# A change to a kernel

A Trainium2 kernel in raw Bass. Each change is traced through the code before it is run; then its result is given, and at the end why.

## The inputs

From the reference program:

~~~python
D_MODEL = 1024
BATCH = 1
SEQ = 256
DEPTH = 2
DEC_BATCH = 8
DEC_SEQ = 8
PAST_LEN = 2048
PAGE_SIZE = 128
MIX_WIDTH = D_MODEL
A_WIDTH = MIX_WIDTH // 2
B_WIDTH = MIX_WIDTH - A_WIDTH
CHUNK_A = 128
A_HEADS = 4
A_HEAD_DIM = A_WIDTH // A_HEADS
B_EXPAND = 128
B_HEADS = B_WIDTH // B_EXPAND
B_DK = B_EXPAND
B_DV = B_WIDTH // B_HEADS
B_QK = B_HEADS * B_DK
CHUNK_B = 64
IN_COLS = 2 * A_WIDTH + 2 * B_QK + 2 * B_WIDTH
SPLITS = [A_WIDTH, 2 * A_WIDTH, 2 * A_WIDTH + B_QK, 2 * A_WIDTH + 2 * B_QK, 2 * A_WIDTH + 2 * B_QK + B_WIDTH]
D_FF = 2816
N_EXPERTS = 8
TOP_K = 2
N_DENSE = (DEPTH + 1) // 2
N_MOE = DEPTH // 2
ALPHA = (2.0 * DEPTH) ** 0.25
BETA = (8.0 * DEPTH) ** -0.25
LN_EPS = 1e-5
RMS_EPS = 1e-6
kernel_name = "hymba_gmlp_hgrn2_deepnorm_adaln_moe_step"
_drawn_inputs = setup_inputs
def setup_inputs(seed: int = 0) -> dict:
    key = jax.random.key(seed)
    ks = jax.random.split(key, 32)
    def nrm(k, shape, scale):
        return jax.random.normal(k, shape, jnp.float32) * scale
    d = D_MODEL
    gate_offset = jnp.concatenate([jnp.zeros((2 * d,), jnp.float32), jnp.ones((d,), jnp.float32),
                                   jnp.zeros((2 * d,), jnp.float32), jnp.ones((d,), jnp.float32)])
    return {
        'x_prompt': nrm(ks[0], (BATCH, SEQ, d), 1.0),
        'x_sample': nrm(ks[1], (DEC_BATCH, DEC_SEQ, d), 1.0),
        'state_hgrn': nrm(ks[2], (DEPTH, DEC_BATCH, B_HEADS, B_DK, B_DV), 0.5),
        'c_prompt': nrm(ks[3], (BATCH, d), 1.0),
        'c_sample': nrm(ks[4], (DEC_BATCH, d), 1.0),
        'w_ada': nrm(ks[5], (DEPTH, d, 6 * d), 0.2 * d ** -0.5),
        'b_ada': nrm(ks[6], (DEPTH, 6 * d), 0.02) + gate_offset,
        'w_in': nrm(ks[7], (DEPTH, d, IN_COLS), d ** -0.5),
        'w_out': nrm(ks[8], (DEPTH, MIX_WIDTH, d), BETA * MIX_WIDTH ** -0.5),
        'a_ln_w': 1.0 + nrm(ks[9], (DEPTH, A_WIDTH), 0.02),
        'a_ln_b': nrm(ks[10], (DEPTH, A_WIDTH), 0.02),
        'a_ws': nrm(ks[11], (DEPTH, A_HEADS, CHUNK_A, CHUNK_A), CHUNK_A ** -0.5),
        'a_bs': 1.0 + nrm(ks[12], (DEPTH, A_HEADS, CHUNK_A), 0.02),
        'lb_logits': nrm(ks[13], (DEPTH, B_QK), 0.5),
        'b_norm_w': 1.0 + nrm(ks[14], (DEPTH, B_DV), 0.02),
        'ln1_w': 1.0 + nrm(ks[15], (DEPTH, d), 0.02),
        'ln1_b': nrm(ks[16], (DEPTH, d), 0.02),
        'ln2_w': 1.0 + nrm(ks[17], (DEPTH, d), 0.02),
        'ln2_b': nrm(ks[18], (DEPTH, d), 0.02),
        'w_ff_gate': nrm(ks[19], (N_DENSE, d, D_FF), d ** -0.5),
        'w_ff_up': nrm(ks[20], (N_DENSE, d, D_FF), d ** -0.5),
        'w_ff_down': nrm(ks[21], (N_DENSE, D_FF, d), BETA * D_FF ** -0.5),
        'w_router': nrm(ks[22], (N_MOE, d, N_EXPERTS), d ** -0.5),
        'e_gate': nrm(ks[23], (N_MOE, N_EXPERTS, d, D_FF), d ** -0.5),
        'e_up': nrm(ks[24], (N_MOE, N_EXPERTS, d, D_FF), d ** -0.5),
        'e_down': nrm(ks[25], (N_MOE, N_EXPERTS, D_FF, d), BETA * D_FF ** -0.5),
    }
def setup_inputs(seed=0):
    import zlib
    import numpy as np
    out = dict(_drawn_inputs(seed))
    spreads = {}
    factors = {'a_ln_w': 8.018, 'a_ln_b': 8.204, 'a_bs': 4.836, 'b_norm_w': 6.038}
    for name, (base, spread) in spreads.items():
        noise = np.random.default_rng([zlib.crc32(name.encode()), seed]).standard_normal(out[name].shape)
        drawn = base * np.exp(spread * noise) if base else spread * noise
        out[name] = __import__('jax').numpy.asarray(drawn.astype(out[name].dtype))
    for name, factor in factors.items():
        out[name] = (out[name] * factor).astype(out[name].dtype)
    return out
~~~

## The kernel

This version passes the check below. Parts that the changes do not touch are left out, as marked.

~~~python
from contextlib import ExitStack
import concourse.bass as bass
from concourse import mybir
ALU = mybir.AluOpType
ACT = mybir.ActivationFunctionType
AX = mybir.AxisListType
F32 = mybir.dt.float32
F32R = mybir.dt.float32r
I32 = mybir.dt.int32
P = 128
class Signal:
    def __init__(self, sem, per=1, base=0):
        self.sem, self.per, self.base = sem, per, base
    def at(self, turn, i=0):
        return turn * self.per + (self.base + i + 1)
def hybrid_trunk(nc, x_prompt, x_sample, state_hgrn, c_prompt, c_sample, w_ada, b_ada, w_in, w_out,
# ... lines 17 to 19 left out
    D = x_prompt.shape[2]
    TP = x_prompt.shape[1]
    NB, DS = x_sample.shape[0], x_sample.shape[1]
    TS = NB * DS
    T = TP + TS
    DEPTH = w_ada.shape[0]
    KD = D // P
# ... lines 27 to 33 left out
    NC = 1 + NB
# ... lines 35 to 40 left out
    CW = 256
    SLOT = KD * CW
    NFC = DFF // CW
    LEVELS = [64, 32, 16, 8, 4, 2, 1]
    NL = len(LEVELS) + 1
    DIAG, FINAL = 0, NL - 1
    assert TP == 2 * P and D == NFC * 0 + KD * P and DEPTH == 2 and DFF % CW == 0 and DS == 8
    WIN_ORDER = [6, 7, 4, 5, 8, 9, 2, 3, 0, 1, 10, 11]
    ADA_A = 2 * KD * P // CW
    NADA = 6 * D // CW
    NWIN = len(WIN_ORDER)
    NWO = D // CW
    RAW, SPL = 4, 3
# ... lines 54 to 61 left out
    for e in range(NE):
        for b in range(NEB):
            MOE_ORDER += [(e, "gate", b, i) for i in range(parts[b])]
# ... lines 65 to 75 left out
    split_keys = [("win", 0, c) for c in WIN_ORDER] + [("wout", 0, c) for c in range(NWO)]
    split_keys += [(k, 0, c) for k, c in FFN_ORDER]
    split_keys += [("win", 1, c) for c in WIN_ORDER] + [("wout", 1, c) for c in range(NWO)]
    split_index = {key: i for i, key in enumerate(split_keys)}
    NSPLIT = len(split_keys)
    NALL = DEPTH * NADA
# ... lines 82 to 93 stand in the diff
        n += cnt_
    assert n == NEARLY
    order = [("ada", i) for i in range(8)] + [("w", 0), ("w", 1), ("ada", 8)]
    order += [("w", 2), ("ada", 9), ("w", 3), ("ada", 10), ("ada", 11)]
    a = ADA_A + 4
    for w in range(NWIN - 2):
        n = sum(c for (v, _), c in GROUPS.items() if v == w + 2)
# ... lines 101 to 112 stand in the diff
    for key in order:
        if key[1] < (NWIN if key[0] == "w" else NEARLY):
            s = key[1] % 2 if key[0] == "w" else 2 + key[1] % 4
        else:
            s, ring = ring % RAW, ring + 1
# ... lines 118 to 121 left out
    RAW_USES = times[:RAW]
    MOE_RAW0 = ring
    assert NR % SPL == 0 and NR % RAW == 0 and all(w % CW == 0 for _, w in EB)
    with ExitStack() as ctx:
        def sb(name, shape, dt=F32, c=ctx):
            return c.enter_context(nc.sbuf_tensor(name, shape, dt))
        def signal(name, per=1, base=0):
            return Signal(ctx.enter_context(nc.semaphore(name)), per, base)
        raw = sb("raw_ring", [P, RAW, SLOT])
# ... lines 131 to 133 left out
        ident = sb("ident", [P, P])
        ones = sb("ones", [P, P])
# ... lines 136 to 151 left out
        nmean = wide[:, 0:T]
# ... lines 153 to 213 left out
            before = sb("before", [P, P], c=c2)
# ... lines 215 to 237 left out
        banks = ctx.enter_context(nc.psum_tensor("bank", [P, 8, 512], F32))
        bank = [banks[:, i, :] for i in range(8)]
# ... lines 240 to 249 left out
        raw_in = [signal(f"raw_in{i}") for i in range(RAW + 2)]
        hi_ready = signal("hi_ready")
        lo_ready = signal("lo_ready")
# ... lines 253 to 259 stand in the diff
        act_link = signal("act_link")
# ... lines 261 to 275 left out
        D_ready = signal("D_ready", NL)
        E_ready = signal("E_ready", NL)
# ... lines 278 to 322 left out
        stat_act = signal("stat_act", 2 * 5)
# ... lines 324 to 336 left out
        rt_mm = signal("rt_mm")
# ... lines 338 to 378 left out
        TQ = T // 4
        LN_SUM = 1.0 / (32.0 * D)
        QUARTER_SUMS, MEAN_SUMS, ROOT_ROWS = range(3)
        SUMS_COPIED, MEAN_SQUARED, ROOTED, MEAN_COPIED, ROOT_COPIED = range(5)
# ... lines 383 to 407 left out
            return tiled((e_gate if kind == "gate" else e_up)[0, e])[:, k0:k0 + nk, c0:c0 + w]
# ... lines 409 to 418 left out
        def _(sp):
# ... lines 420 to 427 left out
            sp.dma_start(crow[1:NC, :], c_sample).then_inc(crow_in.sem, 16)
# ... lines 429 to 440 left out
            def expert_load(i, before_it):
                e, kind, b, part = MOE_ORDER[i]
                s = moe_raw(i)
                if before_it is None:
                    sp.wait_ge(ada_used.sem, NALL - RAW + i + 1)
                else:
                    sp.wait_ge(lo_ready.sem, before_it)
# ... lines 448 to 457 left out
            for n, (half, t) in enumerate((half, t) for half in range(2) for t in range(NT)):
                t0, nt = TILES[t]
                cols = slice(D // 2 * half, D // 2 * (half + 1))
                if n < RAW:
                    sp.wait_ge(raw_in[n].sem, rounds * (16 * NR // RAW) + 16 * (RAW_USES[n] + 1))
# ... lines 463 to 467 left out
        def _(pool):
# ... lines 469 to 509 left out
            for l in range(DEPTH):
# ... lines 511 to 528 left out
                if l == 0:
                    pool.wait_ge(ada_used.sem, NEARLY)
# ... lines 531 to 534 left out
                pool.wait_ge(lvl_done.sem, lvl_done.at(l, NL - 1))
# ... lines 536 to 573 left out
        def chunk_end(key):
            kind, l, c = key
            if kind == "win":
                w = WIN_ORDER.index(c)
                tiles = sum(NT if WIN_ORDER[v] // 2 in (1, 4) else 2 for v in range(w + 1))
# ... lines 579 to 581 left out
            if kind == "gate":
                return g_mm.sem, g_mm.at(c, 1)
            if kind == "up":
                return u_mm.sem, u_mm.at(c, 1)
            return d_mm.sem, d_mm.at(c, KD - 1)
# ... lines 587 to 595 stand in the diff
            return (0, 7, 3, 4)[f] if p == 0 else 0
        def score_rows(i, t):
# ... lines 598 to 609 left out
        def _(pe):
# ... lines 611 to 619 left out
            def ada(i, turn=True):
                w = slot_as(loaded(pe, ("ada", i)), "ada")
# ... lines 622 to 628 stand in the diff
                b = bank[ada_bank(p)]
                for kk in range(KD // 2):
                    for g in range(4):
                        last = pe.matmul(b[32 * g:32 * g + 32, 0:P], cT[:, KD // 2 * half + kk, :], w[:, kk, g * P:(g + 1) * P],
                                         start=(half == 0 and kk == 0), stop=(half == 1 and kk == KD // 2 - 1))
                last.then_inc(ada_used.sem, 1)
                if turn and half == 1 and p - adas[0] == 1:
                    ada_turn()
# ... lines 637 to 643 stand in the diff
                    ada(i)
            def split_chunk(key):
                i = split_index[key]
# ... lines 647 to 652 left out
            def win_first(l):
                parts_ = [(split_chunk(("win", l, WIN_ORDER[w])), w, m) for w in range(2) for m in range(2)]
                for kk in range(KD):
                    if kk % 2 == 0:
                        pe.wait_ge(h_lo.sem, h_lo.at(l, kk // 2))
                    for (wh, wl), w, m in parts_:
                        cols = slice(m * P, (m + 1) * P)
                        last = split_mm(bank[1 + 2 * w + m][:, 0:T], act_hi[:, kk, :], act_lo[:, kk, :],
                                        wh[:, kk, cols], wl[:, kk, cols], kk == 0, kk == KD - 1)
# ... lines 662 to 668 stand in the diff
            def win(l, w):
                wh, wl = split_chunk(("win", l, WIN_ORDER[w]))
                tok = WIN_ORDER[w] // 2 in (1, 4)
                for m in range(NT if tok else 2):
# ... lines 673 to 676 left out
                    for kk in range(KD):
                        if tok and m == 2:
                            if kk:
                                pe.matmul(b[0:TS, 0:CW], act_hi[:, kk, TP:T], wl[:, kk, :], start=False, stop=False)
                            last = pe.matmul(b[:, 0:CW], stack_r[:, kk, :], wh[:, kk, :], start=(kk == 0), stop=(kk == KD - 1))
                            if kk == 0:
                                pe.matmul(b[0:TS, 0:CW], act_hi[:, kk, TP:T], wl[:, kk, :], start=False, stop=False)
                        elif tok:
                            t0, n = TILES[m]
                            last = split_mm(b[0:n, 0:CW], act_hi[:, kk, t0:t0 + n], act_lo[:, kk, t0:t0 + n],
# ... lines 687 to 712 left out
            def shift(l, i):
                pe.wait_ge(z_ready.sem, z_ready.at(l, KD * i))
                pe.matmul(sum_banks(i)[0][:, 0:T], ones[:], xT[:, 0, :], start=True, stop=True).then_inc(sh_mm.sem, 1)
            def pair_sums(l, i, m):
                a = sum_banks(i)[0]
                if m == 0:
                    pe.wait_ge(sh_ready.sem, sh_ready.at(l, i))
                pe.wait_ge(dev_ready.sem, dev_ready.at(l, KD * i + m + 1))
                pe.wait_ge(sq_ready.sem, sq_ready.at(l, KD * i + m + 1))
                first, end = m == 0, m == KD - 2
                for j in range(2):
                    pe.matmul(a[32 * j:32 * j + 32, 0:T], ones[:, 0:32], xT[:, m + j, :], start=first, stop=end)
                for j in range(2):
                    last = pe.matmul(a[64 + 32 * j:96 + 32 * j, 0:T], ones[:, 0:32], lnx[:, j, :], start=first, stop=end)
                    last.then_inc(sq_used.sem, 1)
            def statistics(l, i):
                a, b = sum_banks(i)
                pe.wait_ge(stat_act.sem, stat_act.at(l, 5 * i + SUMS_COPIED))
                for c, rs in ((a, slice(0, 64)), (b, slice(64, 128))):
                    for j in range(4):
                        last = pe.matmul(c[32 * j:32 * j + 32, 0:TQ], ones[rs, 0:32], lnx[rs, 0, TQ * j:TQ * (j + 1)],
                                         start=True, stop=True)
                last.then_inc(stat_mm.sem, 1)
                pe.matmul(bank[3][:, 0:T], ones[0:64, :], lnx[0:64, 0, :], start=True, stop=True).then_inc(stat_mm.sem, 1)
            def spread_root(l, i):
                pe.wait_ge(stat_act.sem, stat_act.at(l, 5 * i + MEAN_COPIED))
# ... lines 739 to 747 stand in the diff
                    pe.wait_ge(x_in.sem, 16 * 2)
                if n >= 2:
                    pe.wait_ge(first_read.sem, n)
                for kk in range(4):
                    f0 = (4 * (n % 2) + kk) * P
                    last = pe.transpose(bank[1 + n % 2][:, kk * nt:(kk + 1) * nt], xtok[0:nt, t, f0:f0 + P],
                                        ident[0:nt, 0:nt])
# ... lines 755 to 757 left out
            for kk in range(KD):
                last = pe.transpose(bank[3][:, kk * NC:(kk + 1) * NC], crow[:, kk * P:(kk + 1) * P], ident[0:NC, 0:NC])
            last.then_inc(first_T.sem, 1)
            pe.wait_ge(first_read.sem, 1)
            for i in range(ADA_A):
                ada(i)
# ... lines 764 to 766 left out
                if i == 5:
                    pe.wait_ge(rows_in.sem, 16 * NROWS)
                    for l in range(DEPTH):
                        last = pe.transpose(bank[4][:, l * NV:(l + 1) * NV], vrow[:, l, :], ident[0:NV, 0:NV])
                    last.then_inc(first_T.sem, 1)
            ada_turn()
            for l in range(DEPTH):
                for w in range(NWIN):
                    if w == 0:
                        win_first(l)
                    elif w > 1:
                        win(l, w)
# ... lines 779 to 785 stand in the diff
                    if w == 4:
# ... lines 787 to 795 left out
                def mixing(t):
                    n = VTILES[t][2]
                    pe.wait_ge(vn_ready.sem, vn_ready.at(l, t))
# ... lines 799 to 805 stand in the diff
                    for h in range(H):
# ... lines 807 to 809 left out
                def turn_keys(t):
                    _, t0, n = VTILES[t]
                    pe.wait_ge(kd_scaled.sem, kd_scaled.at(l))
                    pe.wait_ge(P_read.sem, P_read.at(l, NL - 1))
                    for h in range(H):
                        last = pe.transpose(bank[3 + t][0:n, h * P:(h + 1) * P], k[:, h, t0:t0 + n], ident[:])
# ... lines 816 to 898 left out
                for j in range(2, KD):
# ... lines 900 to 902 left out
                    if j % 2:
                        pair_sums(l, 0, j - 3)
# ... lines 905 to 915 stand in the diff
                    for kk in range(KD):
                        if kk % 2 == 0:
                            pe.wait_ge(h_lo.sem, h_lo.at(0, 4 + kk // 2))
                        for n, ((wh, wl), b, done) in enumerate(first):
                            cols = slice(n % 2 * P, (n % 2 + 1) * P)
                            last = split_mm(bank[b][:, 0:T], act_hi[:, kk, :], act_lo[:, kk, :], wh[:, kk, cols], wl[:, kk, cols],
# ... lines 922 to 928 stand in the diff
                        if kind == "down":
                            pe.wait_ge(a_lo.sem, a_lo.at(c))
                            for m in range(KD):
# ... lines 932 to 934 left out
                                elif i >= 3:
# ... lines 936 to 943 left out
                                if c == NFC - 1 and m == 6:
                                    pair_sums(l, 1, 0)
                            continue
                        done, read, b0 = (g_mm, g_read, 1) if kind == "gate" else (u_mm, a_ready, 3)
                        for m in range(2):
                            pe.wait_ge(read.sem, read.at(c - 1, m))
                            for kk in range(KD):
                                last = split_mm(bank[b0 + m][:, 0:T], act_hi[:, kk, :], act_lo[:, kk, :],
# ... lines 952 to 963 stand in the diff
                if i >= 4:
                    pe.wait_ge(h2_lo.sem, i - 3)
                for kk in range(4):
                    for r0, r1, t0 in rows_of[t]:
                        last = pe.matmul(bank[1 + i % 4][r0:r1, kk * P:(kk + 1) * P], hf[:, 4 * half + kk, t0:t0 + r1 - r0],
                                         ident[:], start=True, stop=True)
                last.then_inc(h2_T.sem, 1)
            for a in range(4):
                pe.wait_ge(hp_ready.sem, hp_ready.at(DEPTH - 1, 4 + a))
# ... lines 973 to 982 stand in the diff
            pe.wait_ge(rt_row.sem, 1)
            for t in range(NT):
                for r0, r1, t0 in rows_of[t]:
                    last = pe.matmul(bank[5][r0:r1, 384 + t * NE:384 + (t + 1) * NE], lgT[:, t0:t0 + r1 - r0], ident[0:NE, 0:NE],
                                     start=True, stop=True)
            last.then_inc(rt_T.sem, 1)
            def places():
                pe.wait_ge(sel_ready.sem, 1)
                pe.wait_ge(consts.sem, 3 + DEPTH)
                for t, t0, n in VTILES:
                    for u in range(t):
                        pe.matmul(bank[6][:, t * NE:(t + 1) * NE], ones[:], sel[:, u, :], start=(u == 0), stop=False)
# ... lines 995 to 997 left out
                for t, t0, n in VTILES:
                    last = pe.matmul(bank[6][:, NT * NE:(NT + 1) * NE], ones[0:n, :], sel[0:n, t, :],
# ... lines 1000 to 1048 left out
            def turn(rd, e, b):
# ... lines 1050 to 1175 left out
        def _(act):
# ... lines 1177 to 1182 left out
            def make_hi(upto):
                while done[0] <= min(upto, NSPLIT - 1):
# ... lines 1185 to 1188 left out
                    act.activation(w_hi[:, i % SPL, :], slot, ACT.Copy).then_inc(hi_ready.sem, 1)
                    done[0] += 1
            def ada_rows(i):
                p, half = divmod(i, 2)
                if half == 0:
                    return
                act.wait_ge(ada_used.sem, i + 1)
                if p:
                    act.wait_ge(ada_T.sem, p)
                act.activation(ada_wide, bank[ada_bank(p)][:, 0:P], ACT.Copy).then_inc(ada_row.sem, 1)
            def squares(l, i, m):
                if m == 0:
                    act.wait_ge(sh_mm.sem, sh_mm.at(l, i))
                    act.activation(lnx[:, 2, :], sum_banks(i)[0][:, 0:T], ACT.Copy, scale=1.0 / P).then_inc(sh_ready.sem, 1)
# ... lines 1203 to 1205 left out
                    act.wait_ge(sq_used.sem, sq_used.at(l, KD * i + m - 2))
# ... lines 1207 to 1212 stand in the diff
                act.activation(lnx[:, 2, 0:TQ], a[:, 0:TQ], ACT.Square, scale=LN_SUM).then_inc(stat_act.sem, 1)
                act.wait_ge(stat_dve.sem, stat_dve.at(l, 2 * i + VARIANCE))
# ... lines 1215 to 1222 stand in the diff
                act.activation(tok_hi[:, t, 512 * half:512 * half + 512], bank[1 + i % 4][:, :], ACT.Copy).then_inc(h2_hi.sem, 1)
            def modulated(l, i, out):
                sh, sc = 3 * KD * i, 3 * KD * i + KD
                for a in range(4):
                    if (l, i) == (0, 0):
                        act.wait_ge(mod_read.sem, mod_read.at(0, 0))
# ... lines 1229 to 1239 left out
                    if (l, i) != (DEPTH - 1, 1):
                        ks = slice(2 * a, 2 * a + 2)
                        act.wait_ge(hp_ready.sem, hp_ready.at(l, 4 * i + a))
                        act.wait_ge(hs_ready.sem, hs_ready.at(l, 4 * i + a))
# ... lines 1244 to 1251 stand in the diff
                    act.wait_ge(raw_in[s].sem, rd * (16 * NR // RAW) + 16 * (RAW_USES[s] + i // RAW + 1))
                    if i >= SPL:
                        act.wait_ge(w_used.sem, w_used.at(rd, i - SPL))
                    act.activation(w_hi[:, (NSPLIT + i) % SPL, :], raw[:, s, :], ACT.Copy).then_inc(hi_ready.sem, 1)
            act.wait_ge(crow_in.sem, 16 * 2)
            act.activation(crow[:], crow[:], ACT.Silu).then_inc(crow_silu.sem, 1)
            for i in range(6):
                ada_rows(i)
            act.wait_ge(vec_ready.sem, 1)
            act.activation(lt[:, 2:4, :], lt[:, 0:2, :], ACT.Exp).then_inc(lt_exp.sem, 1)
            ada_rows(6)
            ada_rows(7)
            make_hi(0)
            evs = [0]
            for l in range(DEPTH):
                modulated(l, 0, hmix)
# ... lines 1268 to 1275 stand in the diff
                    what, half = WIN_ORDER[w] // 2, WIN_ORDER[w] % 2
                    for i in [j for kk in range(KD) for j in group_ada.get((0, kk), [])] if (l, w) == (0, 0) else []:
                        ada_rows(i)
# ... lines 1279 to 1281 left out
                    if w == NWIN - 1:
                        act.wait_ge(D_ready.sem, D_ready.at(l, FINAL))
                        act.activation(D_[:], D_[:], ACT.Exp).then_inc(E_ready.sem, 1)
                    for m in range(NT if what in (1, 4) else 2):
# ... lines 1286 to 1288 left out
                        if what in (1, 4):
                            t0, n = TILES[m]
                            dst = (vtok if what == 1 else itok)[0:n, m, half * CW:(half + 1) * CW]
                            src, func = b[0:n, 0:CW], ACT.Gelu if what == 1 and m < 2 else ACT.Copy
# ... lines 1293 to 1309 left out
                    if w == 2:
                        act.wait_ge(ws_T.sem, ws_T.at(l, 0))
                        act.activation(wsT[:].rearrange("p h t -> p (h t)"), bank[7][:, :], ACT.Copy).then_inc(ws_read.sem, 1)
                    if w == 1:
                        act.wait_ge(h_lo.sem, h_lo.at(l, 3))
                        act.activation(stack_r[:, :, 0:TS], act_hi[:, :, TP:T], ACT.Copy)
                        act.activation(stack_r[:, :, TS:2 * TS], act_lo[:, :, TP:T], ACT.Copy).then_inc(h_hi.sem, 1)
# ... lines 1317 to 1327 left out
                    if w == 8:
                        act.wait_ge(bias_in.sem, 16 * (l + 1))
                        act.activation(bsr[:], ws[0:2], ACT.Copy, scale=-1.0).then_inc(bias_hi.sem, 1)
# ... lines 1331 to 1333 left out
                for t, t0, n in VTILES:
                    act.wait_ge(kd_T.sem, kd_T.at(l, t))
                    act.activation(kd[0:n, t, :], bank[3 + t][0:n, :], ACT.Copy).then_inc(kd_ready.sem, 1)
                act.wait_ge(sp_mm.sem, sp_mm.at(l, 0))
                act.activation(kdsp[:, NT * AW:SLOT], bank[6][:, :], ACT.Copy).then_inc(sp_ready.sem, 1)
                act.wait_ge(mx_read.sem, mx_read.at(l, 2))
                act.activation(act_hi[:, 0:H, :], ug[:, 0:H, :], ACT.Copy).then_inc(mix_hi.sem, 1)
# ... lines 1341 to 1350 left out
                def mixed(t):
                    _, t0, n = VTILES[t]
                    act.wait_ge(ob_ready.sem, ob_ready.at(l, t))
                    act.activation(act_hi[:, H:2 * H, t0:t0 + n], ug[:, H:2 * H, t0:t0 + n], ACT.Copy).then_inc(mix_hi.sem, 1)
# ... lines 1355 to 1379 left out
                deviation(l, 0)
# ... lines 1381 to 1388 stand in the diff
                        for m in range(2):
# ... lines 1390 to 1397 left out
                        act.activation(dT_hi[c % 2].rearrange("p j t -> p (j t)"), aa[:, :], ACT.Copy).then_inc(a_hi.sem, 1)
# ... lines 1399 to 1404 left out
            act.wait_ge(rt_mm.sem, 1)
            act.activation(lgT[:], bank[5][0:NE, 0:T], ACT.Copy).then_inc(rt_row.sem, 1)
# ... lines 1407 to 1418 left out
            act.activation(spread[0:TS, 2, P - TS:P], ident[0:TS, 0:TS], ACT.Copy).then_inc(spread_ready.sem, 1)
            def gathered(rd, p, f):
                act.wait_ge(gx_mm.sem, gx_mm.at(rd, NF * p + f))
                act.activation(xg_hi[p % 2][:, 2 * f:2 * f + 2, :].rearrange("p k s -> p (k s)"),
                               bank[gather_bank(p, f)][:, :], ACT.Copy).then_inc(xg_hi_ready.sem, 1)
# ... lines 1424 to 1433 left out
            def turned(rd, e, b):
# ... lines 1435 to 1439 left out
                act.activation(aT_hi[:].rearrange("p j s -> p (j s)")[:, 0:w], bank[7][:, 0:w], ACT.Copy).then_inc(ea_hi.sem, 1)
# ... lines 1441 to 1449 left out
            def experts(rd):
# ... lines 1451 to 1454 left out
                for e in range(NE):
# ... lines 1456 to 1468 left out
                    for b in range(1, NEB):
# ... lines 1470 to 1482 left out
                        if b == 2:
# ... lines 1484 to 1488 left out
                            act.activation(GT[:, TP:T], bank[0][:, 2 * MW + P - TS:2 * MW + P], ACT.Copy).then_inc(GT_read.sem, 1)
# ... lines 1490 to 1506 left out
            for n in POOL_OUT:
# ... lines 1508 to 1511 left out
                act.activation(xtok[0:nt, t, cols], xtok[0:nt, t, cols], ACT.Copy, scale=fmv[0:nt, t, 3:4]).then_inc(f_by_rs.sem, 1)
        @block.vector
        def _(dve):
# ... lines 1515 to 1547 left out
            def deviation(l, i):
                dve.wait_ge(dev_ready.sem, dev_ready.at(l, KD * i + KD - 1))
                dve.wait_ge(stat_act.sem, stat_act.at(l, 5 * i + MEAN_SQUARED))
# ... lines 1551 to 1553 left out
                dve.wait_ge(stat_act.sem, stat_act.at(l, 5 * i + ROOTED))
                dve.reciprocal(nmean[:, 0:TQ], nmean[:, 0:TQ]).then_inc(stat_dve.sem, 1)
                dve.wait_ge(stat_act.sem, stat_act.at(l, 5 * i + MEAN_COPIED))
                for a in range(2):
                    minus_mean(l, i, a)
                dve.wait_ge(stat_act.sem, stat_act.at(l, 5 * i + ROOT_COPIED))
            def normalise(l, i, a):
# ... lines 1561 to 1563 left out
                dve.tensor_tensor(xT[:, ks, :], xT[:, ks, :], quarter(nmean[:], a), ALU.mult).then_inc(xn_ready.sem, 1)
                dve.wait_ge(xn_ready.sem, xn_ready.at(l, 4 * i + a))
            def modulate(l, i, out):
# ... lines 1567 to 1597 left out
                                             lnA[:, src, w0 + KD + kk:w0 + KD + kk + 1], ALU.mult, ALU.add)
                last.then_inc(x_ready.sem, 1)
# ... lines 1600 to 1606 stand in the diff
                    return
                sc = 4 * KD if part else KD
                ins = dve.tensor_scalar(modT[:, sc:sc + KD, :], modT[:, sc:sc + KD, :], 1.0, None, ALU.add)
                if (l, part) != (0, 0):
                    link(ins)
                    src, w0 = (l, V_LN1W) if part else (l - 1, V_LN2W)
                    w, b = (vecT[:, src, w0 + KD * j:w0 + KD * (j + 1)].unsqueeze(2).to_broadcast([P, KD, NC]) for j in range(2))
# ... lines 1614 to 1617 left out
                ins.then_inc(mod_read.sem, 1)
                dve.wait_ge(mod_read.sem, mod_read.at(l, part))
            def add_gated(m, b, gt, ready, read):
                dve.scalar_tensor_tensor(xT[:, m, 0:TP], b[:, 0:TP], modT[:, gt + m, 0:1], xT[:, m, 0:TP], ALU.mult, ALU.add)
                tmp = nmean[:, m % 2 * TS:(m % 2 + 1) * TS]
                dve.tensor_tensor(tmp.rearrange("p (b s) -> p b s", s=DS), b[:, TP:T].rearrange("p (b s) -> p b s", s=DS),
# ... lines 1624 to 1650 stand in the diff
            link(dve.tensor_tensor(lt[:, 4, :], l0, l1, ALU.max))
            link(dve.tensor_tensor(lt[:, 0, :], l0, lt[:, 4, :], ALU.subtract))
# ... lines 1653 to 1662 left out
            link(dve.tensor_tensor(lbv[:, 0, 0, :], lt[:, 2, :], lt[:, 2, :], ALU.subtract))
# ... lines 1664 to 1671 stand in the diff
                def take(i):
# ... lines 1673 to 1676 left out
                    for t, t0, n in VTILES[:3 if small else 2]:
                        mask = (ident[0:n, 0:n] if i == DIAG else lvl_mask[0:n, i - 1, 0:n]).bitcast(I32)
# ... lines 1679 to 1681 left out
                for w in range(NWIN):
                    make_lo(min(base + w + 2, base + NWIN - 1))
# ... lines 1684 to 1691 stand in the diff
                        for h in range(H):
# ... lines 1693 to 1705 left out
                    if w == NWIN - 1:
                        dve.wait_ge(E_ready.sem, E_ready.at(l, FINAL))
                        dve.tensor_tensor(k[:], k[:], D_[:], ALU.mult).then_inc(kd_scaled.sem, 1)
                    if 5 <= w < 9:
                        dve.wait_ge(proj_read.sem, proj_read.at(l, 10 + NT * (w - 5)))
                        c = WIN_ORDER[w - 1]
                        rows = (vtok if c // 2 == 1 else itok)[0:TS, 2, c % 2 * CW:(c % 2 + 1) * CW]
                        dve.tensor_tensor(rows, rows, low_rows, ALU.add).then_inc(tok_sum.sem, 1)
                    if w == 5:
# ... lines 1715 to 1722 stand in the diff
                        i = w - 4
# ... lines 1724 to 1727 left out
                        b4, d4 = blocks(bc, n, hb), blocks(D_, n, hb)
# ... lines 1729 to 1735 stand in the diff
                        if i:
                            dve.wait_ge(lvl_done.sem, lvl_done.at(l, i))
# ... lines 1738 to 1742 left out
                    if w == NWIN - 2:
                        dve.wait_ge(Z_ready.sem, Z_ready.at(l, NL - 2))
# ... lines 1745 to 1877 left out
                if l == 0:
# ... lines 1879 to 1918 left out
                    make_lo(at[("gate", 1)])
                    for c in range(NFC - 1):
# ... lines 1921 to 1928 stand in the diff
                        if c < NFC - 2:
                            make_lo(at[("gate", c + 2)])
# ... lines 1931 to 1941 left out
            def tokens_low(i):
                half, t = H2[i]
                cols = slice(512 * half, 512 * half + 512)
                r0 = TS if t == 2 else 0
# ... lines 1946 to 1954 stand in the diff
            link(dve.tensor_copy(lg[:, 0], bank[5][:, 384:384 + NT * NE].rearrange("p (t e) -> p t e", e=NE)))
# ... lines 1956 to 2028 left out
            def scattered(rd, e, m):
                dve.wait_ge(sc_mm.sem, sc_mm.at(rd, KD * e + m))
                b = bank[scatter_bank(e, m)]
                if e == NE - 1:
                    gt = 5 * KD + m
                    dve.scalar_tensor_tensor(xT[:, m, 0:TP], b[:, 0:TP], modT[:, gt, 0:1], xT[:, m, 0:TP], ALU.mult, ALU.add)
                    dve.tensor_tensor(accT[:, m, TP:T].rearrange("p (b s) -> p b s", s=DS), b[:, TP:T].rearrange("p (b s) -> p b s", s=DS),
                                      modT[:, gt, 1:NC].unsqueeze(2).to_broadcast([P, NB, DS]), ALU.mult).then_inc(sc_read.sem, 1)
# ... lines 2037 to 2189 left out
~~~

## The check

Each version is built for the chip and then run in the instruction-level simulator with its race detector on. The run must end, and the outputs must be finite and agree with the reference within bounds. A version can fail by a data race, a semaphore race, a deadlock, NaN or inf, wrong values, a read of memory that it has not written, or a refusal by the build. The simulator fills memory that was never written with NaN and refuses most reads of bytes that still belong to an earlier tile.

## Change 1, to the kernel above

~~~diff
--- before.py
+++ after.py
@@ -82,12 +82,13 @@
     GROUPS = {(0, 3): 2, (1, 0): 2}
     for w in range(2, NWIN - 1):
         tok = WIN_ORDER[w] // 2 in (1, 4)
-        if w < 5:
+        if w < 3:
             GROUPS.update({(w, 0): 2, (w, 2): 2} if tok else {(w, 0): 2, (w, 1): 2})
         else:
             GROUPS.update({(w, 1): 2})
-    LATE = 4
-    NEARLY = NALL - 3 * LATE
+    LATE = (6, 6, RAW)
+    NEARLY = NALL - sum(LATE)
+    LATE_AT = [NEARLY, NEARLY + LATE[0], NEARLY + LATE[0] + LATE[1]]
     group_ada, n = {}, ADA_A
     for key, cnt_ in GROUPS.items():
         group_ada[key] = list(range(n, n + cnt_))
@@ -101,12 +102,11 @@
         order += [("ada", i) for i in range(a, a + n // 2)] + ([("w", w + 4)] if w + 4 < NWIN else [])
         order += [("ada", i) for i in range(a + n // 2, a + n)]
         a += n
-    late = {split_index["gate", 0, 1]: NEARLY, split_index["win", 1, WIN_ORDER[2]]: NEARLY + LATE}
+    late = {split_index["gate", 0, 1]: 0, split_index["win", 1, WIN_ORDER[2]]: 1}
     for i in range(NWIN, NSPLIT):
-        order += [("ada", late[i] + j) for j in range(LATE)] if i in late else []
+        order += [("ada", LATE_AT[late[i]] + j) for j in range(LATE[late[i]])] if i in late else []
         order += [("w", i)]
-    order += [("ada", i) for i in range(NEARLY + 2 * LATE, NALL)]
-    assert LATE == RAW
+    order += [("ada", i) for i in range(LATE_AT[2], NALL)]
     assert sorted(i for k, i in order if k == "ada") == list(range(NALL))
     assert sorted(i for k, i in order if k == "w") == list(range(NSPLIT))
     loads, landed, times, holds, ring = [], {}, [0] * (RAW + 2), [None] * (RAW + 2), 0
@@ -253,7 +253,6 @@
         ada_used = signal("ada_used")
         ada_row = signal("ada_row")
         ada_T = signal("ada_T")
-        ada_sum = signal("ada_sum")
         tok_sum = signal("tok_sum", 4)
         mod_read = signal("mod_read", 2)
         dve_link = signal("dve_link")
@@ -587,9 +586,11 @@
         FREE_7 = group_ada[5, 1][0] // 2
         def ada_bank(p):
             if p >= NEARLY // 2:
-                return (5, 6, 7)[p % 3]
+                return (5, 4, 6, 4, 6, 7, 5, 4)[p - NEARLY // 2]
             return (6, 5 if ADA_A // 2 <= p < FREE_7 else 7)[p % 2]
         ada_wide = wide[:, 2 * CW - P:2 * CW]
+        one_of_four = ident[:].rearrange("p (m c) -> p m c", m=4)[:, :, 0:NC]
+        MOD_BEFORE = {ADA_A // 2: (0, 0), NADA // 2: (0, 1), NEARLY // 2: (1, 0), LATE_AT[2] // 2: (1, 1)}
         def scatter_bank(e, m):
             return (5, 7, 3, 4, 6)[m % 5] if e == NE - 1 else 0
         def gather_bank(p, f):
@@ -622,7 +623,7 @@
                 p, half = divmod(i, 2)
                 before_it = [j for j in range(p) if ada_bank(j) == ada_bank(p)]
                 if half == 0 and before_it:
-                    pe.wait_ge(ada_sum.sem, before_it[-1] + 1)
+                    pe.wait_ge(ada_row.sem, before_it[-1] + 1)
                 if half == 0 and p == FREE_7 + 1 - FREE_7 % 2:
                     pe.wait_ge(ws_read.sem, ws_read.at(0, 1))
                     pe.wait_ge(P_read.sem, P_read.at(0, DIAG))
@@ -637,7 +638,11 @@
             def ada_turn():
                 p = adas[0]
                 pe.wait_ge(ada_row.sem, p + 1)
-                pe.transpose(bank[ada_bank(p)][:, P:2 * P], ada_wide, ident[:]).then_inc(ada_T.sem, 1)
+                if p in MOD_BEFORE:
+                    pe.wait_ge(mod_read.sem, mod_read.at(*MOD_BEFORE[p]))
+                c = p % (NADA // 2)
+                pe.matmul(bank[0][:, 4 * NC * c:4 * NC * (c + 1)], ada_wide, one_of_four,
+                          start=True, stop=True).then_inc(ada_T.sem, 1)
                 adas[0] += 1
             def ada_group(l, w, m):
                 for i in group_ada.get((w, m), []) if l == 0 else []:
@@ -662,7 +667,7 @@
                         if kk == KD - 1:
                             last.then_inc(proj.sem, 1)
                     ada_group(l, 0, kk)
-                    if l and kk in (5, 7):
+                    if l and kk == 5:
                         ada_turn()
                 ada_group(l, 1, 0)
                 n_proj[0] += 4
@@ -739,9 +744,26 @@
                 pe.wait_ge(stat_dve.sem, stat_dve.at(l, 2 * i + INVERSE))
                 for j in range(4):
                     js = slice(32 * j, 32 * j + 32)
-                    last = pe.matmul(bank[1 + j][:, 512 - TQ:512], ones[js, :], nmean[js, 0:TQ],
+                    last = pe.matmul(bank[j][:, 512 - TQ:512], ones[js, :], nmean[js, 0:TQ],
                                      start=True, stop=True)
                 last.then_inc(stat_mm.sem, 1)
+            def norm_end(l, i):
+                n0 = LATE_AT[2 * l + i]
+                for j in range(2):
+                    ada(n0 + j, turn=False)
+                for m in range(4 if i else KD - 2, KD, 2):
+                    pair_sums(l, i, m)
+                ada(n0 + 2, turn=False)
+                statistics(l, i)
+                ada_turn()
+                ada(n0 + 3, turn=False)
+                spread_root(l, i)
+                pe.wait_ge(stat_act.sem, stat_act.at(l, 5 * i + ROOT_COPIED))
+                if LATE[2 * l + i] > 4:
+                    ada(n0 + 4, turn=False)
+                ada_turn()
+                if LATE[2 * l + i] > 5:
+                    ada(n0 + 5, turn=False)
             def turn_x(n):
                 t, t0, nt = VTILES[n // 2]
                 if n == 0:
@@ -779,7 +801,7 @@
                     if w == 2:
                         pe.wait_ge(prep_in.sem, 16 * (3 * l + 1))
                         if l:
-                            pe.wait_ge(ada_sum.sem, (NALL - LATE) // 2)
+                            pe.wait_ge(ada_row.sem, LATE_AT[2] // 2)
                         for h in range(H):
                             last = pe.transpose(bank[7][:, h * P:(h + 1) * P], ws[:, h, :], ident[:])
                         last.then_inc(ws_T.sem, 1)
@@ -799,7 +821,7 @@
                     if t == 2:
                         pe.wait_ge(proj_read.sem, proj_read.at(l, NEV - 1))
                     if t == 1 and l == 0:
-                        pe.wait_ge(ada_sum.sem, NEARLY // 2)
+                        pe.wait_ge(ada_row.sem, NEARLY // 2)
                     b = bank[(6, 7, 1)[t]]
                     bias = bsr[:] if t < 2 else bsr[:, :, 0:DS].unsqueeze(2).to_broadcast([2, H, NB, DS])
                     pe.matmul(b[:, 0:H * n], ones[0:2, :].bitcast(F32R), bias, start=True, stop=False)
@@ -905,11 +927,7 @@
                     if j in (2, 4, 6):
                         pe.wait_ge(st_new.sem, st_new.at(l, j // 2 - 1))
                         new_states(j // 2, bank[3:5])
-                pair_sums(l, 0, KD - 2)
-                statistics(l, 0)
-                spread_root(l, 0)
-                for i in range(NEARLY, NEARLY + LATE) if l == 0 else range(NALL - LATE, NALL):
-                    ada(i, turn=False)
+                norm_end(l, 0)
                 if l == 0:
                     first = [(split_chunk((kind, 0, 0)), b0 + m, done) for kind, b0, done in (("gate", 1, g_mm), ("up", 3, u_mm))
                              for m in range(2)]
@@ -922,7 +940,7 @@
                                             kk == 0, kk == KD - 1)
                             if kk == KD - 1:
                                 last.then_inc(done.sem, 1)
-                        if kk in (5, 7):
+                        if kk == 5:
                             ada_turn()
                     for kind, c in FFN_ORDER[2:]:
                         wh, wl = split_chunk((kind, 0, c))
@@ -952,12 +970,8 @@
                                                 wh[:, kk, m * P:(m + 1) * P], wl[:, kk, m * P:(m + 1) * P],
                                                 kk == 0, kk == KD - 1)
                             last.then_inc(done.sem, 1)
-                    for m in range(2, KD, 2):
-                        pair_sums(l, 1, m)
-                    statistics(l, 1)
-                    spread_root(l, 1)
-                    for i in range(NEARLY + LATE, NEARLY + 2 * LATE):
-                        ada(i, turn=False)
+                    pair_sums(l, 1, 2)
+                    norm_end(l, 1)
             rows_of = [[(0, P, 0)], [(0, P, P)], [(0, TS, TP), (TS, P, TP)]]
             def turn_tokens(i):
                 half, t = H2[i]
@@ -973,10 +987,8 @@
                 pe.wait_ge(hs_ready.sem, hs_ready.at(DEPTH - 1, 4 + a))
                 for kk in (2 * a, 2 * a + 1):
                     last = pe.matmul(bank[5][0:NE, 0:T], w_rt[:, kk, :], hf[:, kk, :], start=(kk == 0), stop=(kk == KD - 1))
-                if a in (1, 3):
-                    if a == 3:
-                        last.then_inc(rt_mm.sem, 1)
-                    ada_turn()
+                if a == 3:
+                    last.then_inc(rt_mm.sem, 1)
                 if a == 2:
                     turn_tokens(0)
             turn_tokens(1)
@@ -1207,6 +1219,7 @@
                 act.activation(lnx[:, m % 2, :], xT[:, m, :], ACT.Square).then_inc(sq_ready.sem, 1)
             def deviation(l, i):
                 a = sum_banks(i)[0]
+                ada_rows(LATE_AT[2 * l + i] + 1)
                 act.wait_ge(sq_used.sem, sq_used.at(l, KD * i + KD - 1))
                 act.activation(lnx[:, 0, :], a[:, 0:T], ACT.Copy).then_inc(stat_act.sem, 1)
                 act.wait_ge(stat_mm.sem, stat_mm.at(l, 3 * i + QUARTER_SUMS))
@@ -1215,8 +1228,9 @@
                 act.activation(nmean[:, 0:TQ], nmean[:, 0:TQ], ACT.Sqrt, scale=32.0 * 32.0, bias=eps[:, 2:3]).then_inc(stat_act.sem, 1)
                 act.wait_ge(stat_mm.sem, stat_mm.at(l, 3 * i + MEAN_SUMS))
                 act.activation(lnx[:, 3, :], bank[3][:, 0:T], ACT.Copy, scale=LN_SUM).then_inc(stat_act.sem, 1)
+                ada_rows(LATE_AT[2 * l + i] + 3)
                 act.wait_ge(stat_mm.sem, stat_mm.at(l, 3 * i + ROOT_ROWS))
-                act.activation(nmean.rearrange("p (j t) -> p j t", j=4), banks[:, 1:5, 512 - TQ:512], ACT.Copy).then_inc(stat_act.sem, 1)
+                act.activation(nmean.rearrange("p (j t) -> p j t", j=4), banks[:, 0:4, 512 - TQ:512], ACT.Copy).then_inc(stat_act.sem, 1)
             def tokens_high(i):
                 half, t = H2[i]
                 act.wait_ge(h2_T.sem, i + 1)
@@ -1244,8 +1258,6 @@
                         act.activation(act_hi[:, ks, :], out[:, ks, :], ACT.Copy).then_inc(h_hi.sem, 1)
                         if (l, i, a) == (0, 0, 0):
                             make_hi(1)
-                    elif a in (1, 2):
-                        ada_rows(NALL - LATE + 2 * a - 1)
             def expert_hi(rd, first, upto):
                 for i in range(first, upto + 1):
                     s = moe_raw(i)
@@ -1268,8 +1280,7 @@
                 base = split_index[("win", l, WIN_ORDER[0])]
                 if l:
                     make_hi(base + 2)
-                    for i in range(NEARLY + LATE, NEARLY + 2 * LATE):
-                        ada_rows(i)
+                    ada_rows(LATE_AT[1] + 5)
                 for w in range(NWIN):
                     if w != 1:
                         make_hi(min(base + w + 2, base + NWIN - 1))
@@ -1381,8 +1392,7 @@
                 modulated(l, 1, hf)
                 if l == 0:
                     make_hi(split_index["gate", 0, 1])
-                    for i in range(NEARLY, NEARLY + LATE):
-                        ada_rows(i)
+                    ada_rows(LATE_AT[0] + 5)
                     at = {key: split_index[(key[0], 0, key[1])] for key in FFN_ORDER}
                     make_hi(at[("gate", 1)])
                     for c in range(NFC):
@@ -1600,7 +1610,7 @@
                 dve.wait_ge(x_ready.sem, x_ready.at(src, 1 - i))
             def modulation(l, part):
                 a, b = ((0, 2 * KD), (2 * KD, NM if l == 0 else 5 * KD), (5 * KD, NM))[part]
-                dve.wait_ge(ada_sum.sem, l * (NADA // 2) + b * P // (2 * CW))
+                dve.wait_ge(ada_T.sem, l * (NADA // 2) + b * P // (2 * CW))
                 bias = vecT[:, l, V_ADA + a:V_ADA + b].unsqueeze(2).to_broadcast([P, b - a, NC])
                 link(dve.tensor_tensor(modT[:, a:b, :], bank[0][:, a * NC:b * NC].rearrange("p (m c) -> p m c", c=NC), bias, ALU.add))
                 if part == 2:
@@ -1624,27 +1634,13 @@
                                   modT[:, gt + m, 1:NC].unsqueeze(2).to_broadcast([P, NB, DS]), ALU.mult).then_inc(*read)
                 dve.wait_ge(*ready)
                 return dve.tensor_tensor(xT[:, m, TP:T], xT[:, m, TP:T], tmp, ALU.add)
-            def ada_sums(p):
-                c = p % (NADA // 2)
-                dve.wait_ge(ada_T.sem, p + 1)
-                dve.tensor_copy(bank[0][:, 4 * NC * c:4 * NC * (c + 1)].rearrange("p (m c) -> p m c", c=NC),
-                                bank[ada_bank(p)][:, P:2 * P].rearrange("p (m c) -> p m c", m=4)[:, :, 0:NC]).then_inc(ada_sum.sem, 1)
-            def ada_turned(l, w):
-                groups = [(w, m) for m in range(KD)] if l == 0 else []
-                for p in [i // 2 - 1 for g in groups for i in group_ada.get(g, []) if i % 2 == 0 and i > ADA_A]:
-                    ada_sums(p)
-                if (l, w) == (0, NWIN - 1):
-                    ada_sums(NEARLY // 2 - 1)
             dve.wait_ge(first_T.sem, 1)
             dve.tensor_copy(cT[:, :, 0:NC], bank[3][:, 0:KD * NC].rearrange("p (k c) -> p k c", c=NC)).then_inc(first_read.sem, 1)
-            ada_sums(0)
             for i, (t, half) in enumerate((t, half) for t in range(NT) for half in range(2)):
                 t0, n = TILES[t]
                 dve.wait_ge(first_T.sem, i + 2)
                 dve.tensor_copy(xT[:, 4 * half:4 * half + 4, t0:t0 + n],
                                 bank[1 + i % 2][:, 0:4 * n].rearrange("p (k t) -> p k t", t=n)).then_inc(first_read.sem, 1)
-                if i == 1:
-                    ada_sums(1)
             dve.wait_ge(first_T.sem, 2 * NT + 2)
             link(dve.tensor_copy(vecT[:], bank[4][:, 0:DEPTH * NV].rearrange("p (l v) -> p l v", v=NV)))
             l0, l1 = vecT[:, 0, V_LB:V_LB + H], vecT[:, 1, V_LB:V_LB + H]
@@ -1664,8 +1660,6 @@
             link(dve.tensor_scalar(lbv[:, :, 1, :], lbv[:, :, 0, :], -1.0, 1.0, ALU.mult, ALU.add))
             for l in range(DEPTH):
                 if l == 0:
-                    ada_sums(2)
-                    ada_sums(3)
                     modulation(0, 0)
                 modulate(l, 0, hmix)
                 base = split_index[("win", l, WIN_ORDER[0])]
@@ -1684,8 +1678,6 @@
                     if w == 0 and l == 0:
                         link(dve.tensor_scalar(xT[:], xT[:], ALPHA, None, ALU.mult))
                     if w == 1 and l:
-                        for p in range((NEARLY + LATE) // 2, (NALL - LATE) // 2):
-                            ada_sums(p)
                         modulation(l, 1)
                     if w == 2:
                         dve.wait_ge(proj_read.sem, proj_read.at(l, 3))
@@ -1715,8 +1707,6 @@
                         dve.wait_ge(ws_T.sem, ws_T.at(l, 1))
                         dve.tensor_tensor(wsS[:], bank[7][0:TS, 0:H * TS].rearrange("p (h t) -> p h t", h=H),
                                           same_seq[:].unsqueeze(1).to_broadcast([TS, H, TS]), ALU.mult).then_inc(ws_read.sem, 1)
-                    if not 4 <= w < NL + 3:
-                        ada_turned(l, w)
                     def blocks(ap, n, hb):
                         return ap[:, :, 0:n].rearrange("p h (b j) -> p h b j", j=2 * hb)
                     if w >= 4 and w - 4 < NL - 1:
@@ -1729,7 +1719,6 @@
                         mid = b4[:, :, :, hb - 1:hb].to_broadcast([P, H, n // (2 * hb), hb])
                         dve.tensor_tensor(d4[:, :, :, 0:hb], mid, b4[:, :, :, 0:hb], ALU.subtract)
                         dve.tensor_tensor(d4[:, :, :, hb:2 * hb], b4[:, :, :, hb:2 * hb], mid, ALU.subtract).then_inc(D_ready.sem, 1)
-                        ada_turned(l, w)
                         if l == 0 and w == 5:
                             modulation(0, 1)
                         dve.wait_ge(E_ready.sem, E_ready.at(l, i))
@@ -1921,8 +1910,6 @@
                         if c:
                             gather_down(c - 1)
                         product(c)
-                        for p in range(NEARLY // 2, (NEARLY + LATE) // 2) if c == 0 else []:
-                            ada_sums(p)
                         make_lo(at[("up", c + 1)])
                         low_part(c)
                         make_lo(at[("down", c)])
@@ -1946,9 +1933,7 @@
                 dve.wait_ge(h2_hi.sem, i + 1)
                 dve.tensor_tensor((tok_hi if t == 2 else tok_lo)[r0:P, t, cols], bank[1 + i % 4][r0:P, :],
                                   tok_hi[r0:P, t, cols].bitcast(F32), ALU.subtract).then_inc(h2_lo.sem, 1)
-            ada_sums(NALL // 2 - 2)
             tokens_low(0)
-            ada_sums(NALL // 2 - 1)
             modulation(DEPTH - 1, 2)
             tokens_low(1)
             dve.wait_ge(rt_T.sem, 1)
~~~

### Trace

1. The diff, in order:
- `GROUPS`: two pairs per window only for w < 3, one pair from w = 3. `LATE` becomes (6, 6, 4), with `LATE_AT`.
- `late` / `order`: the raw ring gets six, six and four late ada loads.
- `ada_sum` is removed.
- `ada_bank` gets a new late table. `one_of_four` and `MOD_BEFORE` are new.
- PE `ada`: the bank reuse wait moves to `ada_row`.
- `ada_turn`: a matmul straight into bank 0, columns 36c to 36c+36, after a `mod_read` wait.
- One turn instead of two at `kk == 5`.
- `spread_root`: banks 0..3, columns 432..511. `norm_end` is new.
- `w == 2` and `mixing`: waits on `ada_row`.
- Layer ends call `norm_end`. The router loses its turns.
- ACT: `ada_rows` calls move into `deviation`, and the root copy reads banks 0..3.
- DVE: `modulation` waits on `ada_T`. All `ada_sums` and `ada_turned` are removed.

2. Counts. NADA = 24, NALL = 48, ADA_A = 8. The new groups are (0,3):2, (1,0):2, w=2:4, w=3..10: 8 × 2 = 16. 8 + 4 + 4 + 16 = 32, and NEARLY = 48 − 16 = 32, so `assert n == NEARLY` holds. The indices are (2,0)=[12,13], (2,1)=[14,15], (3,1)=[16,17], (4,1)=[18,19], (5,1)=[20,21], (6,1)=[22,23], (7,1)=[24,25], up to (10,1)=[30,31]. Before the change w=2,3,4 held four each, so (5,1) was [24,25].

3. Operands of the new turn. `ada_wide` is [128,128] and `one_of_four` is [128,4,9], so the output is 36 fp32 columns. Column (m, c) picks row 32m + c, which matches the 32-row groups written by `ada`. The result is the needed transpose. The last write ends at 36·12 = 432. The root columns start at 512 − 80 = 432, so the two touch without overlap. Every write there is a closed group, so clearing the bank's written bits costs nothing. The arithmetic holds.

4. Bank 0 between PE writes and DVE reads. `MOD_BEFORE` = {4:(0,0), 12:(0,1), 16:(1,0), 22:(1,1)}. The read bounds are `modulation(0,0)`: 16·128/512 = 4 turns; (0,1): 48·128/512 = 12; (1,0): 12+4 = 16; (1,1): 12+10 = 22; (1,2): 24. Each of the first four bounds equals the key of the next blocked turn, and no turn comes after 24, so no turn can write bank 0 during these reads. Collisions of the turns with the first four reads are closed by the `mod_read` wait.

5. Does each `modulation` get its turns without needing PE work that depends on DVE? First (0,0): ada(7) turns p=2, and the explicit `ada_turn()` turns p=3, so `ada_T` = 4. This one is met before any window.

6. Next (0,1). The DVE line is unchanged: `if l == 0 and w == 5: modulation(0, 1)`. It now waits for `ada_T` ≥ 12, which is the turn of p = 11. PE issues a turn at `if turn and half == 1 and p - adas[0] == 1`: ada(11) turns p=4, ada(21) turns p=9, ada(23) turns p=10, ada(25) turns p=11. In the old grouping ada(25) sat in (5,1), and DVE at w=5 consumed exactly p=11. In the new one (5,1) ends with ada(21), giving `ada_T` = 10, and ada(25) sits in (7,1). The wait therefore needs PE to get through window 6 and into window 7 while DVE stands in w = 5.

7. Can PE get there? Weights: `make_lo(min(base + w + 2, ...))` at w = 5 has reached chunk 7, so the low parts of windows 6 and 7 exist. Raw loads for w ≤ 7 do not need later DVE work. Weights do not block it.

8. The level pipeline. At DVE w, i = w − 4. D for level i is written first, then comes `modulation(0, 1)` at w = 5, and only then `dve.wait_ge(E_ready.sem, E_ready.at(l, i))`, `if i: dve.wait_ge(lvl_done.sem, lvl_done.at(l, i))` and the scaled operands. So the operands for score index 2 are made after the modulation. There are NL = 8 score indices and windows 4..11, with special PE work at `if w == 4:`. PE's score calls in those windows are left out. The printed ends fit one index per window: DVE's last scaled level is at w = 10, and the pool waits for `lvl_done.at(l, NL - 1)`. With that spacing PE scores index 2 in window 6, ahead of (7,1), and waits for DVE operands that stand behind the modulation.

9. A second link. With FREE_7 = 10, `p == FREE_7 + 1 - FREE_7 % 2` is p = 11, whose half 0 is ada(22) in (6,1). There PE waits for `ws_read.at(0, 1)`, issued by DVE at w = 5 before the modulation, so that part closes. It also waits for `P_read.at(0, DIAG)`. The call of `take(DIAG)` is left out; if it falls after the modulation in w = 5, this alone closes the cycle. A third dependency is the low rows of window 5: they are added by DVE at w = 6 with `tok_sum`. The ACT wait on it is left out.

10. Could another turn supply p = 11 sooner? `ada_turn()` is printed after the first eight adas, at `kk == 5` for `if l`, in the first FFN pass and in `norm_end`. None lies in windows 4..6 of layer 0. Window 4's block is partly unprinted, but p = 11 cannot turn before ada(23) in (6,1) fills its bank and ACT posts `ada_row` = 12. Even an extra turn would come no earlier than (6,1), already behind the `P_read` wait. Removing `ada_sums` changes nothing here, since the count must come from PE.

11. Late part. Norm (0,0) uses p = 16, 17, 18 in banks 5, 4, 6; (0,1) uses 4, 6, 7; (1,0) uses 5, 4. `ada_rows` 33, 35, 37 pair with turns after `statistics`, after `ROOT_COPIED` and at `kk == 5`. The final layer's 45 and 47 get two turns. Load ada 34 reuses the slot of gate 0, so its low part must be made before `statistics`. That order, `sum_banks` and the place of `modulation(1, 0)` are left out. `expert_load` still reuses the slots of adas 44..47, and the ring grows by 4, so its phase is unchanged.

12. Weighing. Arithmetic, bank 0 columns and `mod_read` ordering hold. The fault met first is in layer 0: DVE at w = 5 waits for the turn of p = 11, now issued in PE window 7, while PE in window 6 most likely waits for level operands or `P_read` that DVE gives after that wait. It would not depend on timing. The forecast is a deadlock, with some doubt because PE's score calls are unprinted.

Verdict before the run: it deadlocks (chance of passing: 20 in 100).

### Result

The version deadlocked.

~~~text
DeadlockException: Deadlock detected!
simulate(): machine quiescent with 14 timeline(s) still parked — deadlock:
  Core 0: DVE waits for PE, PE waits for DVE.
  The program has branches, so an instruction said to be still to come may never run.
  Core 0: DVE is stuck at I-15368 (TensorTensor, kernel.py:1615): ada_T (Sem120) is 11 and must be >= 12. PE I-2591 (Matmult, kernel.py:644) would add 1, but comes 91 instructions after I-2495, where PE is stuck; 12 more instructions would add to it.
  Core 0: PE is stuck at I-2495 (EventSemaphore, just 
~~~

## Trying a fix

Steps 6 and 8 found it: DVE, in `modulation(0, 1)`, sees `ada_T` at 11, below 12. PE is stuck 91 instructions before the turn of p = 11, in (7,1); its own wait is cut off. The repair moves the modulation to DVE's w = 7.

~~~diff
--- before.py
+++ after.py
@@ -1720,5 +1720,5 @@
                         dve.tensor_tensor(d4[:, :, :, 0:hb], mid, b4[:, :, :, 0:hb], ALU.subtract)
                         dve.tensor_tensor(d4[:, :, :, hb:2 * hb], b4[:, :, :, hb:2 * hb], mid, ALU.subtract).then_inc(D_ready.sem, 1)
-                        if l == 0 and w == 5:
+                        if l == 0 and w == 7:
                             modulation(0, 1)
                         dve.wait_ge(E_ready.sem, E_ready.at(l, i))
~~~

DVE at w = 7 waits for a turn in (7,1), and the turn of p = 12 in (8,1) waits for `mod_read` from there. The kernel before change 1 had the same spacing through `ada_sums` and its bank waits. A fault hidden so far may show in `norm_end`: the turn of p = 16 waits for `modulation(1, 0)`, whose place is unprinted, and adas 34 and 35 reuse slots of weights just loaded. That leaves the odds near even. Chance of passing: 57 in 100.

The patched version passed the check.

The run confirms that with the call at `w == 7` the deadlock is gone, and that no fault in `norm_end` made the check fail; the patched version was not run on a chip. That PE reaches (7,1) without anything that DVE gives after the modulation in w = 7 rests on PE's score calls, which are left out; for it there is only the run. The patch cures the fault and keeps all of change 1. It gives up having that modulation done in w = 5, so the turn of p = 12 in (8,1) waits for DVE's w = 7. Regrouping the adas so that 25 falls in window 5 would be another place for a repair, but it was not run.

## Why change 1 failed

In-order queues that each wait for a later instruction of the other never move. The rule comes from the code and the message. A chip would hang too (not run); the Trainium skill's page on debugging hangs lists unsatisfiable semaphore waits as a cause.

Before the change the group (5,1) held ada(25), so PE made the awaited turn in the same window in which DVE asked for it.

The trace in hindsight. The forecast was right. Step 6 decided it: (7,1) holds ada(25), while `modulation(0, 1)` stays at `w == 5`. The result confirms its count of 11 after (6,1); the 10 after (5,1) follows from the code.

One reading of step 12 is ruled out: in "PE in window 6 most likely waits for level operands or `P_read`", `P_read` cannot be step 9's. The `P_read` wait in question, step 9's `P_read.at(0, DIAG)`, precedes ada(22), and an `ada_T` of 11 needs ada(23), so PE had passed it. The same count settles step 9's open doubt about `take(DIAG)`.

Step 8's spacing of score calls, step 9's `tok_sum` link and step 11's late part rested on left-out lines. The first result does not settle which wait held PE, the level operands, `tok_sum` or another, nor whether PE stood in window 6 or already in window 7. The patched version passed, so the late part of step 11 does not deadlock in the check.

To carry over. When a change regroups work that feeds a counted semaphore, recompute the window in which each awaited count is issued, and compare it with the place where each consumer waits, a literal window such as `w == 5` included, along with what that consumer's queue must still supply to the producer.
